# A change to a kernel

A Trainium2 kernel in raw Bass. Each change is traced through the code before it is run; then its result is given, and at the end why.

## The inputs

From the reference program:

~~~python
D_MODEL = 1024
BATCH = 1
SEQ = 256
DEPTH = 2
N_EVEN = (DEPTH + 1) // 2
N_ODD = DEPTH // 2
EPS = 1e-6
GRID_W = 64
MEM_LEN = 256
MEM_HEADS = 4
MEM_HEAD_DIM = 64
MEM_WIDTH = MEM_HEADS * MEM_HEAD_DIM
NA_HEADS = 12
NA_HEAD_DIM = 64
NA_WIDTH = NA_HEADS * NA_HEAD_DIM
NA_WIN_ROWS = 8
NA_WIN_COLS = 16
NA_QBLOCK = 16
NA_BAND = 32
GLA_HEADS = 4
GLA_DK = 96
GLA_DV = 192
GLA_KW = GLA_HEADS * GLA_DK
GLA_VW = GLA_HEADS * GLA_DV
GLA_GATE_RANK = 16
GLA_GATE_NORM = 16.0
GLA_CHUNK = 64
D_FF = 2816
N_EXPERTS = 8
TOP_K = 2
D_FF_EXPERT = 3584
MOE_BLOCK = 256
MIX_WIDTH = NA_WIDTH + MEM_WIDTH
EVEN_IN = 3 * NA_WIDTH + MEM_WIDTH
ODD_IN = 2 * GLA_KW + 2 * GLA_VW + 2 * GLA_GATE_RANK + MEM_WIDTH
kernel_name = "hybrid_natten_gla_moe_encoder"
_drawn_inputs = setup_inputs
def setup_inputs(seed: int = 0) -> dict:
    key = jax.random.key(seed)
    ks = iter(jax.random.split(key, 32))
    D = D_MODEL
    def nrm(shape, scale):
        return scale * jax.random.normal(next(ks), shape, jnp.float32)
    def gain(shape):
        return 1.0 + nrm(shape, 0.02)
    return {
        "x": nrm((BATCH, SEQ, D), 1.0),
        "mem": nrm((BATCH, MEM_LEN, D), 1.0),
        "even_norm1": gain((N_EVEN, D)),
        "even_w_in": nrm((N_EVEN, D, EVEN_IN), D ** -0.5),
        "even_rpb": nrm((N_EVEN, NA_HEADS, 2 * NA_WIN_ROWS - 1, 2 * NA_WIN_COLS - 1), 0.2),
        "even_w_out": nrm((N_EVEN, MIX_WIDTH, D), MIX_WIDTH ** -0.5),
        "even_norm2": gain((N_EVEN, D)),
        "even_w_gate": nrm((N_EVEN, D, D_FF), D ** -0.5),
        "even_w_up": nrm((N_EVEN, D, D_FF), D ** -0.5),
        "even_w_down": nrm((N_EVEN, D_FF, D), D_FF ** -0.5),
        "odd_norm1": gain((N_ODD, D)),
        "odd_w_in": nrm((N_ODD, D, ODD_IN), D ** -0.5),
        "odd_w_gk_fwd": nrm((N_ODD, GLA_GATE_RANK, GLA_KW), GLA_GATE_RANK ** -0.5),
        "odd_b_gk_fwd": nrm((N_ODD, GLA_KW), 0.1),
        "odd_w_gk_bwd": nrm((N_ODD, GLA_GATE_RANK, GLA_KW), GLA_GATE_RANK ** -0.5),
        "odd_b_gk_bwd": nrm((N_ODD, GLA_KW), 0.1),
        "odd_g_norm": gain((N_ODD, GLA_DV)),
        "odd_w_out": nrm((N_ODD, MIX_WIDTH, D), MIX_WIDTH ** -0.5),
        "odd_norm2": gain((N_ODD, D)),
        "odd_w_router": nrm((N_ODD, D, N_EXPERTS), D ** -0.5),
        "odd_w_gate": nrm((N_ODD, N_EXPERTS, D, D_FF_EXPERT), D ** -0.5),
        "odd_w_up": nrm((N_ODD, N_EXPERTS, D, D_FF_EXPERT), D ** -0.5),
        "odd_w_down": nrm((N_ODD, N_EXPERTS, D_FF_EXPERT, D), D_FF_EXPERT ** -0.5),
        "mem_norm": gain((D,)),
        "w_mem_kv": nrm((D, 2 * MEM_WIDTH), D ** -0.5),
        "final_norm": gain((D,)),
    }
def setup_inputs(seed=0):
    import zlib
    import numpy as np
    out = dict(_drawn_inputs(seed))
    spreads = {}
    factors = {'even_norm1': 2.964,
     'odd_b_gk_fwd': 17.678,
     'mem_norm': 8.0,
     'final_norm': 21.973,
     'even_norm2': 5.982,
     'odd_w_gk_fwd': 7.024,
     'odd_w_gk_bwd': 8.0,
     'odd_b_gk_bwd': 8.0,
     'odd_g_norm': 59.508,
     'odd_norm2': 8.0,
     'odd_norm1': 2.762}
    for name, (base, spread) in spreads.items():
        noise = np.random.default_rng([zlib.crc32(name.encode()), seed]).standard_normal(out[name].shape)
        drawn = base * np.exp(spread * noise) if base else spread * noise
        out[name] = __import__('jax').numpy.asarray(drawn.astype(out[name].dtype))
    for name, factor in factors.items():
        out[name] = (out[name] * factor).astype(out[name].dtype)
    return out
~~~

## The kernel

This version passes the check below. Parts that the changes do not touch are left out, as marked.

~~~python
from contextlib import ExitStack
import concourse.bass as bass
from concourse import mybir
ALU = mybir.AluOpType
ACT = mybir.ActivationFunctionType
F32 = mybir.dt.float32
F32R = mybir.dt.float32r
I32 = mybir.dt.int32
AX_X = mybir.AxisListType.X
P = 128
D = 1024
T = 256
TT = T // P
KD = D // P
EPS = 1e-6
HEAD = 64
# ... lines 17 to 23 left out
GH, DK, DV = 4, 96, 192
KW, VW = GH * DK, GH * DV
CH = 64
NCH = T // CH
RANK = 16
# ... lines 29 to 33 left out
CUT = 3
# ... lines 35 to 37 left out
FC = 512
# ... lines 39 to 50 left out
S_OUT0 = S_IN0 + N_IN0
S_FF = S_OUT0 + N_OUT
# ... lines 53 to 59 stand in the diff
def moe_pieces(j):
    found = []
# ... lines 62 to 80 left out
def mix_tile(item):
    return item // 2 if item < 16 else 6 + (item - 16) // 2
# ... lines 83 to 85 left out
    same = (i // CH) == (j // CH)
# ... lines 87 to 115 left out
def build(nc, col, tables, shifts, x, mem, gains, rpb, gate_aug, g_norm, router, mem_kv, even_in, even_out,
          even_gate, even_up, even_down, odd_in, odd_out, exp_gate, exp_up, exp_down, out):
    with ExitStack() as ctx:
        def sb(name, shape, dt=F32):
            return ctx.enter_context(nc.sbuf_tensor(name, shape, dt))
        def sem(name):
            return ctx.enter_context(nc.semaphore(name))
        ps = ctx.enter_context(nc.psum_tensor("ps", [P, 8, 512], F32))
# ... lines 124 to 128 left out
        xt_hi = sb("xt_hi", [P, KD, T], F32R)
        xt_lo = sb("xt_lo", [P, KD, T], F32R)
        hT_hi = sb("hT_hi", [P, 2, 512], F32R)
        hT_lo = sb("hT_lo", [P, 2, 512], F32R)
        gain = sb("gain", [P, D])
        cst = sb("cst", [P, max(a + n for a, n in col.values())])
        mkT = sb("mkT", [P, 2, T])
        mv = sb("mv", [P, 2, 256])
# ... lines 137 to 140 left out
        gnb = sb("gnb", [P, DV])
# ... lines 142 to 150 left out
        def take(n):
            a = top[0]
            top[0] += n
            assert top[0] <= ARENA, top[0]
            return arena[:, a:a + n]
# ... lines 156 to 158 left out
        ident, iota = const("ident"), const("iota")
# ... lines 160 to 170 left out
        qg = take(GH * T).rearrange("p (h t) -> p h t", h=GH)
        kg = take(GH * T).rearrange("p (h t) -> p h t", h=GH)
# ... lines 173 to 179 stand in the diff
        qe_at = top[0]
        qe = take(2 * GH * T).rearrange("p (d x) -> p d x", d=2)
# ... lines 182 to 184 left out
        decay = take(2 * GH * NCH).rearrange("p (d n) -> p d n", d=2)
        gss = take(3 * 2 * GH).rearrange("p (x n) -> p x n", x=3)
        junk = arena[:, qe_at - 2 * DV:qe_at].rearrange("p (b n) -> p b n", b=2)
# ... lines 188 to 199 stand in the diff
        silu_sb = take(2 * 512).rearrange("p (b n) -> p b n", b=2)
        hid = take(2 * 512).rearrange("p (b n) -> p b n", b=2)
        pick = take(TT * P).rearrange("p (t s) -> p t s", t=TT)
# ... lines 203 to 208 left out
        def moe_raw(j):
# ... lines 210 to 213 left out
            for where, i, halves in moe_pieces(j):
                pieces.append((at, flat[where][:, HALF * i:HALF * (i + halves)]))
                at += HALF * halves
            return pieces
# ... lines 218 to 224 stand in the diff
            return ps[:, 4 + (first_bank + 2 * c + t) % 4, :]
        top[0] = r_at
# ... lines 227 to 236 left out
        def STATE_PS(d, k):
            bank, place = ((0, 0), (1, 0), (0, 1))[k] if d == 0 else ((1, 1), (2, 0), (5, 0))[k]
# ... lines 239 to 241 left out
        hi_ready, lo_ready, slot_done = sem("hi_ready"), sem("lo_ready"), sem("slot_done")
        tables_in, rpb_in, mem_in, x_in, gain_in = (
            sem("tables_in"), sem("rpb_in"), sem("mem_in"), sem("x_in"), sem("gain_in"))
        gnorm_in, router_in, gate_w_in, stored = (
            sem("gnorm_in"), sem("router_in"), sem("gate_w_in"), sem("stored"))
        half_ready, zT_ones, at_zeroed = sem("half_ready"), sem("zT_ones"), sem("at_zeroed")
        sumsq_ready, eps_added, rstd_ready, xn_ready = (
            sem("sumsq_ready"), sem("eps_added"), sem("rstd_ready"), sem("xn_ready"))
        turned, xt_hi_ready, xt_lo_ready = sem("turned"), sem("xt_hi_ready"), sem("xt_lo_ready")
        kv_copied_a, kv_copied_v = sem("kv_copied_a"), sem("kv_copied_v")
        rp_zeroed, rp_parts, bias_mm, bias_ready = sem("rp_zeroed"), sem("rp_parts"), sem("bias_mm"), sem("bias_ready")
        in0_copied_a, in0_copied_v = sem("in0_copied_a"), sem("in0_copied_v")
        scores_done, scores_max, probs_exp, probs_ready, probs_turned, probsT_ready, heads_done = (
            sem("scores_done"), sem("scores_max"), sem("probs_exp"), sem("probs_ready"),
            sem("probs_turned"), sem("probsT_ready"), sem("heads_done"))
        mix_hi, mix_lo, out_bank, out_added = sem("mix_hi"), sem("mix_lo"), sem("out_bank"), sem("out_added")
# ... lines 258 to 265 stand in the diff
            sem("exps_done"), sem("diff_ready"), sem("qk_ready"))
        kd_exp, kd_ready, kd_turned, kdt_ready = (
            sem("kd_exp"), sem("kd_ready"), sem("kd_turned"), sem("kdt_ready"))
        state_done, states_ready, at_done, at_ready, o_done, o_squared, o_ms, o_rstd, o_ready = (
            sem("state_done"), sem("states_ready"), sem("at_done"), sem("at_ready"), sem("o_done"),
            sem("o_squared"), sem("o_ms"), sem("o_rstd"), sem("o_ready"))
        sgn_ready, o_turned = sem("sgn_ready"), sem("o_turned")
        rt_cut = sem("rt_cut")
# ... lines 274 to 287 left out
        def _(sp):
# ... lines 289 to 322 left out
            for c in range(FF_N + 1):
                if c < FF_N:
                    put(ff_slot("gate", c), g3[:, :, FF_W * c:FF_W * (c + 1)])
                    put(ff_slot("up", c), u3[:, :, FF_W * c:FF_W * (c + 1)])
                if c >= 1:
# ... lines 328 to 338 stand in the diff
            def expert_loads(base, e, count=UNIT_SLOTS, first_unit=False):
# ... lines 340 to 342 left out
                for c in range(NC):
                    for half in range(2):
                        cols = slice(FC * c, FC * (c + 1))
# ... lines 346 to 377 left out
        def _(act):
            cut = [0]
            def high_to(last):
                while cut[0] <= last:
                    n = cut[0]
                    w = slot_width(n)
                    if n < S_MOE:
                        act.wait_ge(landed[n % RAW], 16 * (n // RAW + 1))
                    else:
                        act.wait_ge(moe_land[n - S_MOE], 16)
                    if n >= CUT:
                        act.wait_ge(slot_done, n - CUT + 1)
                    act.activation(w_hi[:, n % CUT, 0:w], raw[:, n % RAW, 0:w], ACT.Copy).then_inc(hi_ready, 1)
                    cut[0] += 1
            def products(n):
                high_to(n + CUT)
                act.wait_ge(slot_done, n + 1)
            def mean_squares(i, src, pieces):
                for t, n in pieces:
                    cols = slice(512 * n, 512 * (n + 1))
# ... lines 398 to 405 left out
            def attention(first, n, s, pT, steps):
                for step in steps:
                    if step < n:
                        i = first + step
                        act.wait_ge(scores_max, i + 1)
                        for t in range(2):
                            act.activation(s[:, i % 3, t, :], s[:, i % 3, t, :], ACT.Exp,
                                           bias=stat[:, i, t, 0:1],
                                           accum_out=stat[:, i, t, 1:2]).then_inc(probs_exp, 1)
                    if 2 <= step < n + 2:
                        i = first + step - 2
# ... lines 417 to 428 stand in the diff
            high_to(0)
# ... lines 430 to 433 left out
            act.wait_ge(slot_done, 2)
            for b in range(2):
                act.activation(mkT[:, b, :], ps[:, 4 + b, 0:T], ACT.Copy).then_inc(kv_copied_a, 1)
# ... lines 437 to 463 left out
            for c in range(FF_N):
# ... lines 465 to 470 left out
                if c >= 2:
                    act.wait_ge(slot_done, ff_slot("down", c - 2) + 1)
                act.activation(hT_hi[:, c % 2, :], hid[:, c % 2, :], ACT.Copy).then_inc(ff_hi, 1)
            high_to(S_IN1 - 2 + CUT)
            for q, piece in enumerate(BY_TOKEN):
# ... lines 476 to 502 stand in the diff
            for i in range(4):
# ... lines 504 to 530 stand in the diff
                               ps[:, b, :].rearrange("p (k t) -> p k t", k=2), ACT.Copy).then_inc(mix_hi, 1)
            for i in range(GH):
                if i == GH - 1:
# ... lines 534 to 605 left out
        def _(pool):
# ... lines 607 to 609 left out
            def inverse_root(i, pieces):
                for t in range(TT):
# ... lines 612 to 616 left out
                    pool.tensor_tensor(rstd[:, k:k + 1], ss[:, k, 0:1], mhalf[:, 0:1], ALU.pow
                                       ).then_inc(rstd_ready, 1)
# ... lines 619 to 627 stand in the diff
                pool.wait_ge(o_squared, TT * (i + 1))
                k = slice(TT * i, TT * (i + 1))
                pool.tensor_scalar(gss[:, 1, k], gss[:, 0, k], 1.0 / DV, EPS, ALU.mult, ALU.add).then_inc(o_ms, 1)
# ... lines 631 to 635 left out
        def _(dve):
# ... lines 637 to 643 left out
            def low_to(last):
                while cut[0] <= last:
                    n = cut[0]
                    w = slot_width(n)
                    dve.wait_ge(hi_ready, n + 1)
                    dve.tensor_tensor(w_lo[:, n % CUT, 0:w], raw[:, n % RAW, 0:w],
                                      w_hi[:, n % CUT, 0:w].bitcast(F32), ALU.subtract).then_inc(lo_ready, 1)
                    cut[0] += 1
            def products(n):
                low_to(n + CUT)
                dve.wait_ge(slot_done, n + 1)
# ... lines 655 to 669 left out
            def attention(first, n, s, pairs0, steps):
                for step in steps:
                    if step < n:
                        i = first + step
                        dve.wait_ge(scores_done, i + 1)
                        if step >= 3:
                            dve.wait_ge(probs_turned, i - 2)
                        for t in range(2):
                            src = ps[:, score_bank(i), T * t:T * (t + 1)]
                            if i < NA_HEADS:
                                x0 = i * NDR + 2 - 2 * t
                                mark(dve.scalar_tensor_tensor(
                                    s[:, i % 3, t, :], src, float(HEAD) ** -0.5,
                                    bias[:, x0:x0 + ROWS, :].rearrange("p x c -> p (x c)"), ALU.mult, ALU.add))
                            else:
                                mark(dve.tensor_scalar(s[:, i % 3, t, :], src, float(HEAD) ** -0.5, None, ALU.mult))
                        settle()
                        dve.tensor_reduce(stat[:, i, :, 0], s[:, i % 3], AX_X, ALU.max,
                                          negate=True).then_inc(scores_max, 1)
                    if 1 <= step <= n:
                        i = first + step - 1
                        dve.wait_ge(probs_exp, 2 * i + 2)
                        mark(dve.reciprocal(stat[:, i, :, 2], stat[:, i, :, 1]))
                        settle()
                        for t in range(2):
                            dve.tensor_scalar(s[:, i % 3, t, :], s[:, i % 3, t, :], stat[:, i, t, 2:3], None,
                                              ALU.mult).then_inc(probs_ready, 1)
# ... lines 697 to 704 stand in the diff
                    for t in range(TT):
                        if t == 0:
                            dve.wait_ge(out_bank, banks + c + 1)
                        else:
                            dve.wait_ge(slot_done, slot0 + 2 * c + 2)
                        hs = h[:, t, 512 * c:512 * (c + 1)]
                        dve.tensor_tensor(hs, hs, out_ps(first_bank, c, t), ALU.add).then_inc(out_added, 1)
# ... lines 712 to 776 left out
            for q, (t, n) in enumerate(BY_TOKEN):
                if q < 3:
                    dve.wait_ge(ff_bank, q + 1)
                else:
                    dve.wait_ge(slot_done, S_IN1)
                hs = h[:, t, 512 * n:512 * (n + 1)]
# ... lines 783 to 833 stand in the diff
                for t in range(TT):
                    dve.scalar_tensor_tensor(o1[:, t, c], o_ps(i, t), gss[:, 2, TT * i + t:TT * i + t + 1],
                                             sg[:, t, c], ALU.mult, ALU.mult).then_inc(o_ready, 1)
# ... lines 837 to 840 left out
            for i in range(GH):
# ... lines 842 to 859 left out
                for half in range(2):
                    r = slice(CH * half, CH * (half + 1))
# ... lines 862 to 877 stand in the diff
                    dve.wait_ge(sgn_ready, 1)
# ... lines 879 to 972 left out
            with dve.Fori(0, n_more + E) as u:
# ... lines 974 to 1007 left out
                for n in range(2):
                    k = slice(4 * n, 4 * n + 4)
                    dve.wait_ge(y_hi_ready, u * 2 + (n + 1))
                    dve.tensor_tensor(y_lo[:, k, :], ps[:, 5 + n, :].rearrange("p (k t) -> p k t", k=4),
                                      y_hi[:, k, :].bitcast(F32), ALU.subtract).then_inc(y_lo_ready, 1)
                for q, (t, n) in enumerate(BY_HALF):
                    hs = h[:, t, 512 * n:512 * (n + 1)]
                    dve.wait_ge(scattered, u * 4 + (q + 1))
                    dve.scalar_tensor_tensor(hs, ps[:, q, :], u_wt[:, t, bass.ds(u, 1)], hs, ALU.mult, ALU.add
                                             ).then_inc(h_added, 1)
                low_unit(UNIT_SLOTS - 2 + CUT)
# ... lines 1019 to 1028 stand in the diff
            def part(pair, *idx):
                return [a[(slice(None),) + idx] for a in pair]
            xt = (xt_hi, xt_lo)
            hT = (hT_hi, hT_lo)
            def turn(i):
                for t in range(TT):
                    for k in range(KD):
                        if k % 4 == 0:
                            pe.wait_ge(xn_ready, 4 * i + 2 * t + k // 4 + 1)
                        o = T * (k % 2) + P * t
# ... lines 1039 to 1045 stand in the diff
                    pe.wait_ge(lo_ready, n + 1)
                    if fresh is not None:
                        pe.wait_ge(*fresh[half])
                    for g, (dst, form, tok, cols) in enumerate(groups):
                        if before_last is not None and half == 0 and g == len(groups) - 1:
                            before_last()
# ... lines 1052 to 1061 stand in the diff
            all_t = slice(0, T)
            tok = [slice(P * t, P * (t + 1)) for t in range(TT)]
            def norm_halves(i):
                return [(xt_lo_ready, 4 * i + 2), (xt_lo_ready, 4 * i + 4)]
            def attention(first, n, pT, q_of, k_of, v_of, pairs0, steps):
                ahead = 1 if first == 0 else 0
                for step in steps:
                    if step < n:
                        i = first + step
                        r = slice(HEAD * (i % 2), HEAD * (i % 2) + HEAD)
                        banks = 4 if first == 0 else 2
                        if step >= banks:
                            pe.wait_ge(scores_max, i - banks + 1)
                        for t in range(TT):
                            ins = pe.matmul(ps[:, score_bank(i), T * t:T * (t + 1)], q_of(i)[r, tok[t]], k_of(i)[r, :],
                                            start=True, stop=True)
                        ins.then_inc(scores_done, 1)
# ... lines 1079 to 1103 stand in the diff
                for g in range(g0, g1):
                    if g >= 2:
# ... lines 1106 to 1146 left out
            attention(*attention0, range(0, 2))
            project(S_IN0 + 8, gs, halves=range(1, 2))
# ... lines 1149 to 1159 stand in the diff
                if c < FF_N:
                    for kind in ("gate", "up"):
# ... lines 1162 to 1174 left out
                if c >= 1:
# ... lines 1176 to 1180 left out
                    for t in range(TT):
                        for half in range(2):
# ... lines 1183 to 1186 left out
                                           i == 0 and j == 0, i == FF_N - 1 and j == 1)
                            if i == FF_N - 1 and (t, half) != BY_TOKEN[-1]:
# ... lines 1189 to 1234 stand in the diff
                    for t in range(TT):
# ... lines 1236 to 1248 stand in the diff
                        n = k if d == 0 else 3 - k
                        r = slice(CH * (n % 2), CH * (n % 2) + CH)
# ... lines 1251 to 1253 left out
            def chunk_products(i):
                for t in range(TT):
                    for d in range(2):
# ... lines 1257 to 1263 stand in the diff
                pe.wait_ge(o_ready, TT * (b + 2))
                for k in (2 * b, 2 * b + 1):
                    for t in range(TT):
# ... lines 1267 to 1279 stand in the diff
                    state_products(i + 1)
                pe.wait_ge(states_ready, 2 * (i + 1))
# ... lines 1282 to 1286 left out
                for t in range(TT):
                    c0 = DV * t
                    pe.matmul(ps[:, 6 + i % 2, c0:c0 + DV], at[:, i % 2, t, :], v1[:, t, DV * i:DV * (i + 1)],
                              start=True, stop=False, skip_group_check=True)
                    for d in range(2):
                        for half in range(2):
# ... lines 1293 to 1295 left out
                            if 0 <= k <= 2:
                                ins = pe.matmul(ps[CH * half:CH * half + CH, 6 + i % 2, c0:c0 + DV],
                                                qe[0:DK, d, o:o + CH], state_bufs[i % 2][0:DK, d, k, :],
# ... lines 1299 to 1305 stand in the diff
            for k in range(KD):
                if k % 2 == 0:
# ... lines 1308 to 1432 left out
~~~

## The check

Each version is built for the chip and then run in the instruction-level simulator with its race detector on. The run must end, and the outputs must be finite and agree with the reference within bounds. A version can fail by a data race, a semaphore race, a deadlock, NaN or inf, wrong values, a read of memory that it has not written, or a refusal by the build. The simulator fills memory that was never written with NaN and refuses most reads of bytes that still belong to an earlier tile.

## Change 1, to the kernel above

~~~diff
--- before.py
+++ after.py
@@ -53,7 +53,9 @@
 S_IN1 = S_FF + N_FF
 S_OUT1 = S_IN1 + N_IN1
 S_MOE = S_OUT1 + N_OUT
-IN1_COLS = [(0, KW), (KW, KW)] + [(2 * KW + 384 * i, 384) for i in range(4)] + [(2 * KW + 2 * VW, 2 * RANK + 256)]
+IN1_COLS = ([(2 * KW + 2 * VW, 2 * RANK + 256), (0, KW), (KW, KW)]
+            + [(2 * KW + VW + 384 * i, 384) for i in range(2)] + [(2 * KW + 384 * i, 384) for i in range(2)])
+I_Z, I_Q, I_K, I_G, I_V = S_IN1, S_IN1 + 2, S_IN1 + 4, S_IN1 + 6, S_IN1 + 10
 BY_TOKEN = [(t, n) for t in range(TT) for n in range(2)]
 BY_HALF = [(t, n) for n in range(2) for t in range(TT)]
 BIAS_A, BIAS_B, BIAS_GROUPS = 4, 6, -(-GRID_W // 7)
@@ -173,7 +175,6 @@
         v1 = take(TT * VW).rearrange("p (t n) -> p t n", t=TT)
         sg = take(TT * VW).rearrange("p (t n) -> p t n", t=TT)
         qm1 = take(2 * T).rearrange("p (i t) -> p i t", i=2)
-        z_sb = take(TT * 32).rearrange("p (t n) -> p t n", t=TT)
         glog = take(2 * TT * KW).rearrange("p (d t n) -> p d t n", d=2, t=TT)
         kdt = glog
         bt = take(2 * GH * T).rearrange("p (d x) -> p d x", d=2)
@@ -188,12 +189,12 @@
         state_bufs = [states, arena[:, qe_at - 2 * GH * T:qe_at - 2 * GH * T + 6 * DV].rearrange(
             "p (d k n) -> p d k n", d=2, k=3)]
         top[0] = qe_at
-        s_b = take(3 * 2 * T).rearrange("p (b t m) -> p b t m", b=3, t=2)
         pT_b = states[:].rearrange("p d k n -> p (d k n)")[:, 0:4 * T].rearrange("p (b j q) -> p b j q", b=2, j=2)
         top[0] = ke_at
         gk_w = take(2 * KW)
-        zT = take(2 * T).rearrange("p (d t) -> p d t", d=2)
+        zT = take(T)
         xn_flat = xn[:].rearrange("p t d -> p (t d)")
+        s_b = xn_flat[:, 0:3 * 2 * T].rearrange("p (b t m) -> p b t m", b=3, t=2)
         o1 = xn_flat[:, 0:TT * VW].rearrange("p (t n) -> p t n", t=TT)
         at = xn_flat[:, TT * VW:TT * VW + 2 * TT * P].rearrange("p (b t s) -> p b t s", b=2, t=TT)
         top[0] = 0
@@ -218,7 +219,14 @@
         def cum_ps(d):
             return ps[0:DK, 6 - 2 * d:8 - 2 * d, :].rearrange("p b (n c) -> p (b n) c", c=CH)
         def score_bank(i):
-            return (0, 1, 6, 7)[i % 4] if i < 16 else i % 2
+            return (0, 1, 6, 7)[i % 4] if i < 16 else 4 + i % 2
+        def probs_bank(i):
+            return 2 + i % 2 if i < 16 else 6
+        def pair_bank(i):
+            return 4 + i // 2 % 2 if i < 16 else 3
+        def mix_dst(pair, i):
+            mem1 = (i - 16) // 2
+            return pair[0][:, mix_tile(i), :] if i < 16 else pair[1][:, 0, T * mem1:T * (mem1 + 1)]
         def o_ps(i, t):
             return ps[:, 6 + i % 2, DV * t:DV * (t + 1)]
         def out_ps(first_bank, c, t):
@@ -258,8 +266,8 @@
         ff_silu, ff_hid, ff_hi, ff_lo, ff_bank, ff_added = (
             sem("ff_silu"), sem("ff_hid"), sem("ff_hi"), sem("ff_lo"), sem("ff_bank"), sem("ff_added"))
         in1_copied_a, in1_copied_v = sem("in1_copied_a"), sem("in1_copied_v")
-        zT_done, zT_ready, gate_done, gate_abs, gate_exp, gate_ln, gate_ready = (
-            sem("zT_done"), sem("zT_ready"), sem("gate_done"), sem("gate_abs"), sem("gate_exp"),
+        gk_zeroed, zT_ready, gate_done, gate_abs, gate_exp, gate_ln, gate_ready = (
+            sem("gk_zeroed"), sem("zT_ready"), sem("gate_done"), sem("gate_abs"), sem("gate_exp"),
             sem("gate_ln"), sem("gate_ready"))
         cum_done, blast_ready, decay_ready, exps_done, diff_ready, qk_ready = (
             sem("cum_done"), sem("blast_ready"), sem("decay_ready"),
@@ -328,11 +336,14 @@
                     put(ff_slot("down", c - 1), d3[:, 2 * (c - 1):2 * c, :])
                 if c == 3:
                     next_gain(3)
+                    sp.wait_ge(gk_zeroed, 1)
+                    for d in range(2):
+                        cols = slice(KW * d, KW * (d + 1))
+                        sp.dma_start(gk_w[RANK * d:RANK * (d + 1), cols], gate_aug[0:RANK, cols]).then_inc(gate_w_in, 16)
+                    sp.dma_start(gk_w[2 * RANK:2 * RANK + 1, :], gate_aug[RANK:RANK + 1, :]).then_inc(gate_w_in, 16)
             for i, (c0, width) in enumerate(IN1_COLS):
                 halves(S_IN1 + 2 * i, odd_in, c0, width)
                 if i == 2:
-                    sp.wait_ge(ff_added, 4)
-                    sp.dma_start(gk_w[0:RANK + 1, :], gate_aug).then_inc(gate_w_in, 16)
                     next_gain(4)
             for c in range(2):
                 halves(S_OUT1 + 2 * c, odd_out, 512 * c, 512)
@@ -417,12 +428,12 @@
                         act.wait_ge(probs_turned, i + 1)
                         if step >= 4:
                             act.wait_ge(heads_done, i - 1)
-                        act.activation(pT[:, i % 2].rearrange("p j q -> p (j q)"), ps[:, 2 + i % 2, :],
+                        act.activation(pT[:, i % 2].rearrange("p j q -> p (j q)"), ps[:, probs_bank(i), :],
                                        ACT.Copy).then_inc(probsT_ready, 1)
                     if step >= 4 and step % 2 == 0:
                         i = first + step - 3
                         act.wait_ge(heads_done, i + 1)
-                        act.activation(xt_hi[:, mix_tile(i), :], ps[:, 4 + i // 2 % 2, 0:T],
+                        act.activation(mix_dst((xt_hi, hT_hi), i), ps[:, pair_bank(i), 0:T],
                                        ACT.Copy).then_inc(mix_hi, 1)
             act.wait_ge(mem_in, 16)
             mean_squares(0, mem_sb, BY_TOKEN)
@@ -476,27 +487,12 @@
                 act.wait_ge(ff_added, q + 1)
                 mean_squares(3, h, [piece])
             turned_high(3)
-            products(S_IN1 + 1)
-            for i in (0, 2):
-                act.activation(qg[0:DK, i, :], ps[0:DK, 4 + i, 0:T], ACT.Copy,
-                               scale=float(DK) ** -0.5).then_inc(in1_copied_a, 1)
-            products(S_IN1 + 3)
-            for i in (0, 2):
-                act.activation(kg[0:DK, i, :], ps[0:DK, i, 0:T], ACT.Copy).then_inc(in1_copied_a, 1)
-            for c in range(2):
-                products(S_IN1 + 4 + 2 * c + 1)
-                act.activation(v1[:, 0, 384 * c:384 * (c + 1)], ps[:, 4 + 2 * c, 0:384],
-                               ACT.Copy).then_inc(in1_copied_a, 1)
-            for c in range(2):
-                products(S_IN1 + 8 + 2 * c + 1)
-                for t in range(TT):
-                    act.activation(sg[:, t, 384 * c:384 * (c + 1)], ps[:, 2 * c + t, 0:384],
-                                   ACT.Silu).then_inc(in1_copied_a, 1)
-            products(S_IN1 + 12)
-            act.wait_ge(slot_done, S_IN1 + 14)
-            for t in range(TT):
-                act.activation(z_sb[:, t, :], ps[:, 4 + t, 0:32], ACT.Copy).then_inc(in1_copied_a, 1)
-            attention(16, 4, s_b, pT_b, range(0, 2))
+            def pair_of(x, bank):
+                return ps[0:DK, bank, :].rearrange("p (h t) -> p h t", h=2)
+            products(I_Z + 1)
+            act.activation(qm1.rearrange("p i t -> p (i t)"), ps[:, 5, :], ACT.Copy).then_inc(in1_copied_a, 1)
+            products(I_Q + 1)
+            act.activation(qg[0:DK, 0:2, :], pair_of(qg, 0), ACT.Copy, scale=float(DK) ** -0.5).then_inc(in1_copied_a, 1)
             for i in range(4):
                 act.wait_ge(gate_done, i + 1)
                 act.activation(glog[:, i // 2, i % 2, :], ps[:, 4 + i, 0:KW], ACT.Abs).then_inc(gate_abs, 1)
@@ -504,27 +500,42 @@
                 g = glog[:, i // 2, i % 2, :]
                 act.wait_ge(gate_abs, i + 1)
                 act.activation(g, g, ACT.Exp, scale=-1.0).then_inc(gate_exp, 1)
-            attention(16, 4, s_b, pT_b, range(2, 3))
             for i in range(4):
                 g = glog[:, i // 2, i % 2, :]
                 act.wait_ge(gate_exp, i + 1)
                 act.activation(g, g, ACT.Ln, bias=1.0).then_inc(gate_ln, 1)
-            attention(16, 4, s_b, pT_b, range(3, 6))
+            products(I_K + 1)
+            act.activation(kg[0:DK, 0:2, :], pair_of(kg, 2), ACT.Copy).then_inc(in1_copied_a, 1)
             for d in range(2):
-                if d == 1:
-                    attention(16, 4, s_b, pT_b, range(6, 7))
                 act.wait_ge(diff_ready, d + 1)
                 act.activation(bt[0:DK, d], bt[0:DK, d], ACT.Exp).then_inc(kd_exp, 1)
-            for d in (1, 0):
+            for d in range(2):
                 for dst, sign in ((qe, 1.0), (ke, -1.0)):
                     act.activation(dst[0:DK, d].rearrange("p (n c) -> p n c", c=CH), cum_ps(d), ACT.Exp,
                                    scale=sign).then_inc(exps_done, 1)
                 act.activation(decay[0:DK, d], blast[0:DK, d], ACT.Exp).then_inc(decay_ready, 1)
-                if d == 1:
-                    for i in range(4):
-                        act.wait_ge(kd_turned, i + 1)
-                        act.activation(kdt[:, i // 2, i % 2, :], ps[:, i, 0:KW], ACT.Copy).then_inc(kdt_ready, 1)
-            high_to(S_IN1 + 13 + CUT)
+            def gates_silu(c):
+                products(I_G + 2 * c + 1)
+                act.activation(sg[:, :, 384 * c:384 * (c + 1)], ps[:, 2 * c:2 * c + 2, 0:384],
+                               ACT.Silu).then_inc(in1_copied_a, 1)
+            gates_silu(0)
+            for d in range(2):
+                act.wait_ge(kd_turned, 2 * d + 2)
+                act.activation(kdt[:, d], ps[:, 4 + 2 * d:6 + 2 * d, 0:KW], ACT.Copy).then_inc(kdt_ready, 1)
+            gates_silu(1)
+            attention(16, 4, s_b, pT_b, range(0, 1))
+            high_to(I_V + CUT)
+            attention(16, 4, s_b, pT_b, range(1, 2))
+            act.wait_ge(slot_done, I_V + 2)
+            act.activation(v1[:, 0, 0:384], ps[:, 0, 0:384], ACT.Copy).then_inc(in1_copied_a, 1)
+            high_to(I_V + 1 + CUT)
+            attention(16, 4, s_b, pT_b, range(2, 3))
+            high_to(I_V + 2 + CUT)
+            attention(16, 4, s_b, pT_b, range(3, 4))
+            act.wait_ge(slot_done, I_V + 4)
+            act.activation(v1[:, 0, 384:768], ps[:, 2, 0:384], ACT.Copy).then_inc(in1_copied_a, 1)
+            attention(16, 4, s_b, pT_b, range(4, 7))
+            high_to(I_V + 3 + CUT)
             def heads_high(b):
                 act.wait_ge(o_turned, b + 1)
                 act.activation(xt_hi[:, 2 * b:2 * b + 2, :],
@@ -619,9 +630,13 @@
             inverse_root(0, BY_TOKEN)
             inverse_root(1, BY_TOKEN)
             inverse_root(2, BY_HALF)
+            pool.wait_ge(out_added, 4)
+            pool.wait_ge(rstd_ready, 6)
+            nc.gpsimd.memset(gk_w[0:2 * RANK], 0.0).then_inc(gk_zeroed, 1)
+            pool.wait_ge(gk_zeroed, 1)
+            nc.gpsimd.memset(zT[2 * RANK:2 * RANK + 1], 1.0).then_inc(zT_ones, 1)
+            pool.wait_ge(zT_ones, 1)
             inverse_root(3, BY_TOKEN)
-            pool.wait_ge(ff_added, 4)
-            nc.gpsimd.memset(zT[0:32], 1.0).then_inc(zT_ones, 1)
             pool.wait_ge(turned, 16)
             nc.gpsimd.memset(at, 0.0).then_inc(at_zeroed, 1)
             for i in range(GH):
@@ -697,8 +712,8 @@
                     if step >= 5 and step % 2 == 1:
                         i = first + step - 4
                         dve.wait_ge(mix_hi, pairs0 + step // 2 - 1)
-                        dve.tensor_tensor(xt_lo[:, mix_tile(i), :], ps[:, 4 + i // 2 % 2, 0:T],
-                                          xt_hi[:, mix_tile(i), :].bitcast(F32), ALU.subtract).then_inc(mix_lo, 1)
+                        dve.tensor_tensor(mix_dst((xt_lo, hT_lo), i), ps[:, pair_bank(i), 0:T],
+                                          mix_dst((xt_hi, hT_hi), i).bitcast(F32), ALU.subtract).then_inc(mix_lo, 1)
             def add_out(slot0, banks, first_bank):
                 for c in range(2):
                     low_to(slot0 + 2 * c + CUT)
@@ -783,51 +798,53 @@
                 dve.tensor_tensor(hs, hs, ps[:, 4 + 2 * t + n, :], ALU.add).then_inc(ff_added, 1)
             norm(3, h)
             turned_low(3)
-            products(S_IN1 + 1)
-            for i in (1, 3):
-                dve.tensor_scalar(qg[0:DK, i, :], ps[0:DK, 4 + i, 0:T], float(DK) ** -0.5, None,
-                                  ALU.mult).then_inc(in1_copied_v, 1)
-            products(S_IN1 + 3)
-            for i in (1, 3):
-                dve.tensor_copy(kg[0:DK, i, :], ps[0:DK, i, 0:T]).then_inc(in1_copied_v, 1)
-            for c in range(2):
-                products(S_IN1 + 4 + 2 * c + 1)
-                dve.tensor_copy(v1[:, 1, 384 * c:384 * (c + 1)], ps[:, 4 + 2 * c + 1, 0:384]).then_inc(in1_copied_v, 1)
-            products(S_IN1 + 11)
-            low_to(S_IN1 + 12 + CUT)
-            dve.wait_ge(slot_done, S_IN1 + 14)
-            for i in range(2):
-                dve.tensor_copy(qm1[:, i, :], ps[:, 6 + i, 0:T]).then_inc(in1_copied_v, 1)
-            dve.wait_ge(zT_done, 1)
-            dve.wait_ge(zT_ones, 1)
-            dve.tensor_copy(zT[0:RANK], ps[0:RANK, 4, :].rearrange("p (d t) -> p d t", d=2)).then_inc(zT_ready, 1)
-            attention(16, 4, s_b, 8, range(0, 3))
+            products(I_Z + 1)
+            dve.tensor_copy(zT[0:2 * RANK], ps[0:2 * RANK, 4, 0:T]).then_inc(zT_ready, 1)
+            products(I_Q + 1)
+            dve.tensor_scalar(qg[0:DK, 2:4, :], ps[0:DK, 1, :].rearrange("p (h t) -> p h t", h=2), float(DK) ** -0.5,
+                              None, ALU.mult).then_inc(in1_copied_v, 1)
             for i in range(4):
                 g = glog[:, i // 2, i % 2, :]
                 dve.wait_ge(gate_ln, i + 1)
                 dve.scalar_tensor_tensor(g, ps[:, 4 + i, 0:KW], 0.0, g, ALU.min, ALU.subtract
                                          ).then_inc(gate_ready, 1)
-            attention(16, 4, s_b, 8, range(3, 5))
-            def kd_times_k(d):
-                dve.wait_ge(kd_exp, d + 1)
-                dve.tensor_tensor(bt[0:DK, d], bt[0:DK, d], kg[0:DK].rearrange("p h t -> p (h t)"),
-                                  ALU.mult).then_inc(kd_ready, 1)
+            products(I_K + 1)
+            dve.tensor_copy(kg[0:DK, 2:4, :], ps[0:DK, 3, :].rearrange("p (h t) -> p h t", h=2)).then_inc(in1_copied_v, 1)
             for d in range(2):
-                if d == 1:
-                    attention(16, 4, s_b, 8, range(5, 8))
-                    kd_times_k(0)
                 dve.wait_ge(cum_done, 2 * d + 2)
                 dve.tensor_copy(blast[0:DK, d], cum_ps(d)[:, :, CH - 1 if d == 0 else 0]).then_inc(blast_ready, 1)
                 dve.wait_ge(blast_ready, d + 1)
                 dve.tensor_tensor(bt[0:DK, d].rearrange("p (n c) -> p n c", c=CH),
                                   blast[0:DK, d].unsqueeze(2).broadcast_to([DK, GH * NCH, CH]), cum_ps(d),
                                   ALU.subtract).then_inc(diff_ready, 1)
-            kd_times_k(1)
-            for d in (1, 0):
+            dve.wait_ge(in1_copied_a, 3)
+            for d in range(2):
+                dve.wait_ge(kd_exp, d + 1)
+                dve.tensor_tensor(bt[0:DK, d], bt[0:DK, d], kg[0:DK].rearrange("p h t -> p (h t)"),
+                                  ALU.mult).then_inc(kd_ready, 1)
+            for d in range(2):
                 for x, (dst, src) in enumerate(((qe, qg), (ke, kg))):
-                    dve.wait_ge(exps_done, 2 * (1 - d) + x + 1)
+                    dve.wait_ge(exps_done, 2 * d + x + 1)
                     dve.tensor_tensor(dst[0:DK, d], dst[0:DK, d], src[0:DK].rearrange("p h t -> p (h t)"),
                                       ALU.mult).then_inc(qk_ready, 1)
+            low_to(I_G + 3 + CUT)
+            attention(16, 4, s_b, 8, range(0, 1))
+            low_to(I_V + CUT)
+            dve.wait_ge(gnorm_in, 16)
+            sg8 = sg.rearrange("p t (h n) -> p (t h) n", n=DV)
+            dve.wait_ge(in1_copied_a, 5)
+            dve.tensor_tensor(sg8, sg8, gnb[:].unsqueeze(1).broadcast_to([P, TT * GH, DV]),
+                              ALU.mult).then_inc(sgn_ready, 1)
+            attention(16, 4, s_b, 8, range(1, 2))
+            dve.wait_ge(slot_done, I_V + 2)
+            dve.tensor_copy(v1[:, 1, 0:384], ps[:, 1, 0:384]).then_inc(in1_copied_v, 1)
+            low_to(I_V + 1 + CUT)
+            attention(16, 4, s_b, 8, range(2, 3))
+            low_to(I_V + 2 + CUT)
+            attention(16, 4, s_b, 8, range(3, 4))
+            dve.wait_ge(slot_done, I_V + 4)
+            dve.tensor_copy(v1[:, 1, 384:768], ps[:, 7, 0:384]).then_inc(in1_copied_v, 1)
+            attention(16, 4, s_b, 8, range(4, 8))
             def o_norm(i):
                 c = slice(DV * i, DV * (i + 1))
                 dve.wait_ge(o_rstd, i + 1)
@@ -862,16 +879,10 @@
                     for d, mask in enumerate((mask_f, mask_b)):
                         dve.copy_predicated(
                             at[r, i % 2, :, r], mask[r, r].unsqueeze(1).broadcast_to([CH, TT, CH]),
-                            ps[r, 3 + i % 2, P * d:P * (d + 1)].rearrange("p (t c) -> p t c", t=TT)
+                            ps[r, 4 - i % 2, P * d:P * (d + 1)].rearrange("p (t c) -> p t c", t=TT)
                         ).then_inc(at_ready, 1)
                         if d == 0:
                             dve.wait_ge(at_ready, 4 * i + 2 * half + 1)
-                if i == 0:
-                    dve.wait_ge(gnorm_in, 16)
-                    sg8 = sg.rearrange("p t (h n) -> p (t h) n", n=DV)
-                    dve.wait_ge(in1_copied_a, 12)
-                    dve.tensor_tensor(sg8, sg8, gnb[:].unsqueeze(1).broadcast_to([P, TT * GH, DV]),
-                                      ALU.mult).then_inc(sgn_ready, 1)
                 if i == 1:
                     low_to(S_IN1 + 13 + CUT)
                 if i >= 1:
@@ -1019,10 +1030,10 @@
             norm(5, h)
         @block.tensor
         def _(pe):
-            def mul3(dst, a, b, start, stop):
-                pe.matmul(dst, a[0], b[0], start=start, stop=False)
-                pe.matmul(dst, a[0], b[1], start=False, stop=False)
-                return pe.matmul(dst, a[1], b[0], start=False, stop=stop)
+            def mul3(dst, a, b, start, stop, shared=False):
+                pe.matmul(dst, a[0], b[0], start=start, stop=False, skip_group_check=shared)
+                pe.matmul(dst, a[0], b[1], start=False, stop=False, skip_group_check=shared)
+                return pe.matmul(dst, a[1], b[0], start=False, stop=stop, skip_group_check=shared)
             def slot(n, k):
                 w = slot_width(n)
                 return [a[:, n % CUT, 0:w].rearrange("p (k n) -> p k n", k=k) for a in (w_hi, w_lo)]
@@ -1039,7 +1050,12 @@
                         ins = pe.transpose(ps[:, k // 2, o:o + P], xn[:, t, P * k:P * (k + 1)], ident)
                         if t == 1 and k % 2 == 1:
                             ins.then_inc(turned, 1)
-            def project(n0, groups, fresh=None, bank_done=None, halves=range(2), before_last=None):
+            def tokens_of(k, tok):
+                return part(xt, k, tok)
+            def mixed_of(k, tok):
+                return part(xt, k, tok) if k < 6 else part(hT, 0, slice(T * (k - 6) + tok.start, T * (k - 6) + tok.stop))
+            def project(n0, groups, fresh=None, bank_done=None, halves=range(2), before_last=None, second=(),
+                        left=tokens_of):
                 for half in halves:
                     n = n0 + half
                     w = slot(n, 4)
@@ -1052,10 +1068,10 @@
                         for k4 in range(4):
                             k = 4 * half + k4
                             a = part(w, k4, cols)
-                            b = part(xt, k, tok)
+                            b = left(k, tok)
                             if form == "by token":
                                 a, b = b, a
-                            ins = mul3(dst, a, b, k == 0, k == KD - 1)
+                            ins = mul3(dst, a, b, k == 0 and g not in second, k == KD - 1, shared=bool(second))
                         if bank_done is not None and half == 1 and g < len(groups) - 1:
                             ins.then_inc(bank_done, 1)
                     ins.then_inc(slot_done, 1)
@@ -1079,25 +1095,27 @@
                     if 2 + ahead <= step < n + 2 + ahead:
                         i = first + step - 2 - ahead
                         pe.wait_ge(probs_ready, 2 * i + 2)
-                        if i >= first + 2:
+                        if first == 0 and i >= first + 2:
                             pe.wait_ge(probsT_ready, i - 1)
+                        if first == 16 and i >= first + 1:
+                            pe.wait_ge(probsT_ready, i)
                         s = s_a if first == 0 else s_b
                         for t in range(TT):
                             for j in range(2):
                                 o = T * j + P * t
-                                ins = pe.transpose(ps[:, 2 + i % 2, o:o + P], s[:, i % 3, t, P * j:P * (j + 1)],
+                                ins = pe.transpose(ps[:, probs_bank(i), o:o + P], s[:, i % 3, t, P * j:P * (j + 1)],
                                                    ident)
                         ins.then_inc(probs_turned, 1)
                     if step >= 3 + ahead:
                         i = first + step - 3 - ahead
                         r = slice(HEAD * (i % 2), HEAD * (i % 2) + HEAD)
                         pe.wait_ge(probsT_ready, i + 1)
-                        if first == 16 and i % 2 == 0:
-                            pe.wait_ge(gate_ready, (i - first) // 2 + 1)
-                        if i >= first + 4 and i % 2 == 0:
-                            pe.wait_ge(mix_lo, pairs0 + (i - first) // 2 - 1)
+                        if first == 0 and i >= 4 and i % 2 == 0:
+                            pe.wait_ge(mix_lo, pairs0 + i // 2 - 1)
+                        if first == 16 and i == 18:
+                            pe.wait_ge(mix_lo, pairs0 + 1)
                         for j in range(2):
-                            ins = pe.matmul(ps[r, 4 + i // 2 % 2, 0:T], v_of(i, j), pT[:, i % 2, j, :],
+                            ins = pe.matmul(ps[r, pair_bank(i), 0:T], v_of(i, j), pT[:, i % 2, j, :],
                                             start=(j == 0), stop=(j == 1))
                         ins.then_inc(heads_done, 1)
             def bias_products(g0, g1):
@@ -1149,11 +1167,11 @@
             pe.wait_ge(in0_copied_a, 10)
             pe.wait_ge(in0_copied_v, 10)
             attention(*attention0, range(2, 20))
-            def project_out(slot0, first_bank, fresh, before_last=None):
+            def project_out(slot0, first_bank, fresh, before_last=None, left=tokens_of):
                 for c in range(2):
                     project(slot0 + 2 * c, [(out_ps(first_bank, c, t), "by token", tok[t], slice(0, 512))
                                             for t in range(TT)], fresh=fresh if c == 0 else None,
-                            bank_done=out_bank, before_last=before_last if c == 0 else None)
+                            bank_done=out_bank, before_last=before_last if c == 0 else None, left=left)
             project_out(S_OUT0, 2, [(mix_lo, 4), (mix_lo, 8)])
             turn(2)
             for c in range(FF_N + 1):
@@ -1189,46 +1207,25 @@
                                 ins.then_inc(ff_bank, 1)
                     ins.then_inc(slot_done, 1)
             turn(3)
-            for part_i, b0 in ((0, 4), (1, 0)):
-                project(S_IN1 + 2 * part_i,
-                        [(ps[0:DK, b0 + i, 0:T], "by feature", all_t, slice(DK * i, DK * (i + 1)))
-                         for i in range(GH)], fresh=norm_halves(3) if part_i == 0 else None)
-            for c in range(4):
-                b0 = (4 + 2 * c) % 8
-                pe.wait_ge(in1_copied_a, 2 if c < 2 else 4)
-                pe.wait_ge(in1_copied_v, 2 if c < 2 else 4)
-                project(S_IN1 + 4 + 2 * c, [(ps[:, b0 + t, 0:384], "by token", tok[t], slice(0, 384))
-                                            for t in range(TT)])
-            pe.wait_ge(in1_copied_a, 6)
-            pe.wait_ge(in1_copied_v, 6)
-            project(S_IN1 + 12,
-                    [(ps[:, 4 + t, 0:2 * RANK], "by token", tok[t], slice(0, 2 * RANK)) for t in range(TT)]
-                    + [(ps[:, 6 + i, 0:T], "by feature", all_t, slice(32 + P * i, 32 + P * (i + 1)))
-                       for i in range(2)])
-            pe.wait_ge(in1_copied_a, 12)
-            pe.wait_ge(in1_copied_v, 8)
-            for d in range(2):
-                for t in range(TT):
-                    ins = pe.matmul(ps[0:RANK, 4, T * d + P * t:T * d + P * (t + 1)],
-                                    z_sb[:, t, RANK * d:RANK * (d + 1)], ident, start=True, stop=True)
-            ins.then_inc(zT_done, 1)
-            attention1 = (16, 4, pT_b, lambda i: qm1[:, (i - 16) // 2, :], lambda i: mkT[:, (i - 16) // 2, :],
-                          lambda i, j: mv[:, j, HEAD * (i - 16):HEAD * (i - 15)], 8)
-            attention(*attention1, range(0, 2))
+            project(I_Z, [(ps[0:2 * RANK, 4, 0:T], "by feature", all_t, slice(0, 2 * RANK))]
+                    + [(ps[:, 5, T * i:T * (i + 1)], "by feature", all_t, slice(32 + P * i, 32 + P * (i + 1)))
+                       for i in range(2)], fresh=norm_halves(3), second=(2,))
+            def by_head(n0, b0):
+                project(n0, [(ps[0:DK, b0 + i // 2, T * (i % 2):T * (i % 2 + 1)], "by feature", all_t,
+                              slice(DK * i, DK * (i + 1))) for i in range(GH)], second=(1, 3))
+            by_head(I_Q, 0)
             pe.wait_ge(zT_ready, 1)
-            pe.wait_ge(gate_w_in, 16)
+            pe.wait_ge(zT_ones, 1)
+            pe.wait_ge(in1_copied_a, 1)
+            pe.wait_ge(gate_w_in, 48)
             for i in range(4):
                 d, t = i // 2, i % 2
-                pe.matmul(ps[:, 4 + i, 0:KW], zT[0:RANK + 1, d, tok[t]], gk_w[0:RANK + 1, KW * d:KW * (d + 1)],
+                pe.matmul(ps[:, 4 + i, 0:KW], zT[0:2 * RANK + 1, tok[t]], gk_w[0:2 * RANK + 1, KW * d:KW * (d + 1)],
                           start=True, stop=True).then_inc(gate_done, 1)
-            attention(*attention1, range(2, 4))
+            by_head(I_K, 2)
             pe.wait_ge(gate_ready, 4)
             for i in range(4):
                 d = i // 2
-                if i == 2:
-                    attention(*attention1, range(4, 7))
-                if i >= 2:
-                    pe.wait_ge(mix_lo, 9 + i - 2)
                 tri = const("tri_f" if d == 0 else "tri_b")
                 for hh in range(2):
                     hd = 2 * (i % 2) + hh
@@ -1236,13 +1233,33 @@
                         ins = pe.matmul(ps[0:DK, 6 - 2 * d + i % 2, T * hh + P * t:T * hh + P * (t + 1)],
                                         glog[:, d, t, DK * hd:DK * (hd + 1)], tri, start=True, stop=True)
                 ins.then_inc(cum_done, 1)
+            def by_token(n0, banks, halves=range(2)):
+                project(n0, [(ps[:, banks[t], 0:384], "by token", tok[t], slice(0, 384)) for t in range(TT)],
+                        halves=halves)
+            pe.wait_ge(in1_copied_a, 2)
+            pe.wait_ge(in1_copied_v, 1)
+            by_token(I_G, (0, 1))
+            pe.wait_ge(exps_done, 4)
             for i in range(4):
                 d, t = i // 2, i % 2
                 pe.wait_ge(kd_ready, d + 1)
                 for hd in range(GH):
                     o = T * hd + P * t
-                    ins = pe.transpose(ps[:, i, DK * hd:DK * (hd + 1)], bt[0:DK, d, o:o + P], ident[0:DK, 0:DK])
+                    ins = pe.transpose(ps[:, 4 + i, DK * hd:DK * (hd + 1)], bt[0:DK, d, o:o + P], ident[0:DK, 0:DK])
                 ins.then_inc(kd_turned, 1)
+            pe.wait_ge(in1_copied_a, 3)
+            pe.wait_ge(in1_copied_v, 2)
+            by_token(I_G + 2, (2, 3))
+            attention1 = (16, 4, pT_b, lambda i: qm1[:, (i - 16) // 2, :], lambda i: mkT[:, (i - 16) // 2, :],
+                          lambda i, j: mv[:, j, HEAD * (i - 16):HEAD * (i - 15)], 8)
+            pe.wait_ge(kdt_ready, 2)
+            attention(*attention1, range(0, 1))
+            pe.wait_ge(in1_copied_a, 5)
+            for c, banks in enumerate(((0, 1), (2, 7))):
+                for half in range(2):
+                    by_token(I_V + 2 * c, banks, halves=range(half, half + 1))
+                    attention(*attention1, range(2 * c + half + 1, 2 * c + half + 2))
+            attention(*attention1, range(5, 7))
             def state_products(i):
                 for d in range(2):
                     for k in range(3):
@@ -1257,7 +1274,7 @@
                         for half in range(2):
                             o = T * i + P * t + CH * half
                             c0 = P * d + CH * t
-                            ins = pe.matmul(ps[CH * half:CH * half + CH, 3 + i % 2, c0:c0 + CH],
+                            ins = pe.matmul(ps[CH * half:CH * half + CH, 4 - i % 2, c0:c0 + CH],
                                             ke[0:DK, d, o:o + CH], qe[0:DK, d, o:o + CH], start=True, stop=True)
                 ins.then_inc(at_done, 1)
             def turn_heads(b):
@@ -1267,13 +1284,16 @@
                         o = T * (k % 2) + P * t
                         ins = pe.transpose(ps[:, b, o:o + P], o1[:, t, P * k:P * (k + 1)], ident)
                 ins.then_inc(o_turned, 1)
-            pe.wait_ge(kdt_ready, 4)
+            pe.wait_ge(in1_copied_a, 7)
+            pe.wait_ge(in1_copied_v, 4)
             state_products(0)
             pe.wait_ge(qk_ready, 4)
             chunk_products(0)
             for i in range(GH):
                 if i + 1 < GH:
-                    if i >= 1:
+                    if i == 0:
+                        pe.wait_ge(mix_lo, 10)
+                    else:
                         pe.wait_ge(at_ready, 4 * i)
                     chunk_products(i + 1)
                     pe.wait_ge(states_ready, 2 * (i + 1))
@@ -1299,7 +1319,7 @@
                                                 start=False, stop=True, skip_group_check=True)
                 ins.then_inc(o_done, 1)
             turn_heads(1)
-            project_out(S_OUT1, 0, [(mix_lo, 12), (mix_lo, 13)], before_last=lambda: turn_heads(2))
+            project_out(S_OUT1, 0, [(mix_lo, 12), (mix_lo, 13)], before_last=lambda: turn_heads(2), left=mixed_of)
             turn(4)
             pe.wait_ge(rt_cut, 2)
             pe.wait_ge(xt_hi_ready, 20)
~~~

### Trace

1. The hunks, in order.
- `IN1_COLS` is reordered: z+mem-q (288 wide), q, k, two gate pieces, two v pieces. Names `I_Z..I_V` = S_IN1 + 0, 2, 4, 6, 10 (S below).
- Arena: `z_sb` is gone, `zT` becomes `take(T)`, and `s_b` moves to `xn_flat[:, 0:1536]`.
- `score_bank` for i>=16 is 4+i%2. New `probs_bank` (6), `pair_bank` (3), `mix_dst` (hT, column T*mem1).
- Semaphores: `gk_zeroed` in, `zT_done` out.
- SP: three `gk_w` DMAs at FF c==3, `gate_w_in` to 48.
- ACT, Pool, DVE: new order of the odd input copies, gates, decays and attention; new memsets; the sg product moves; the `at` bank is 4-i%2.
- PE: `second`, `left`, `shared`; the odd projections, gates, cumulative sums, turns and attention are reordered.

2. Columns. The old list placed v at 2KW+384i for i=0,1 and the gate at i=2,3, which is 2KW+VW+384(i-2). The new indices 3,4 are the gate and 5,6 are v, so slots S+6..9 are gate and S+10..13 are v. They match `I_G` and `I_V`. `slot_width` is left out. The only odd width, 288, now stands first.

3. Does `start=False` on a group's first matmul read stale sums? In `project(I_Z...)` group 1 writes bank 5 columns 0:256 with start at k=0. Group 2 takes columns 256:512 without start. By the Trainium skill's PSUM page, the start matmul clears the bits of the whole bank over the written quadrants. Group 2 therefore overwrites at its first matmul and then adds. Both cover 128 partitions. In `by_head`, heads 0,1 share a bank and heads 2,3 the next; `second=(1, 3)`, and all have 96 partitions. Group 0's later matmuls have no start, so no clearing follows. Half 1 only adds. This is correct.

4. Gate weights. Pool zeroes `gk_w[0:32]` after `out_added` 4 and `rstd_ready` 6 (three roots, two each). SP waits `gk_zeroed` and then loads rows 0:16 with columns 0:384, rows 16:32 with columns 384:768, and row 32 whole: 3*16 = 48. zT rows 0:32 come from DVE and row 32 from Pool; PE waits `zT_ready`, `zT_ones` and 48. With K=33, the zero blocks remove the other direction and row 32 adds the bias.
Do the bytes still belong to FF data? silu and hid fill arena columns 0:2048, while `ke_at` lies after qg, kg, v1, sg and more. The even attention ended before `out_added` 4. Does SP hang at c==3? Pool's wait needs only norm 2, which precedes the FF. No cycle.

5. First banks. `project(I_Z)` writes 4,5 after `xt_lo_ready` 14 and 16, hence after DVE's `ff_added` reads. Q takes 0,1 after the turn banks were read. The gate matmuls write 4..7: bank 4 is freed by `zT_ready`, bank 5 by `in1_copied_a` 1. K takes 2,3. Cumulative sums write 6,7 and then 4,5 after `gate_ready` 4, which follows both Abs and the DVE read of each bank.

6. ACT against DVE on the cumulative banks. DVE reads d=0 and d=1 and increments `diff_ready` to 1 and 2. ACT waits for 2 before its first `cum_ps` read, so no pair collides. `bt*kg` waits `in1_copied_a` 3 (qm1, qg, kg). DVE's own half of kg was written before the `blast_ready` instruction whose increment DVE waits on, and the VectorE queue is strict FIFO. `exps_done` order is qe0, ke0, qe1, ke1, matching `2 * d + x + 1`.

7. ACT counts: qm1 1, qg 2, kg 3, silu 4 and 5, v1 6 and 7. DVE counts: qg 1, kg 2, v1 3 and 4. PE's gate banks 0,1 wait a 2, v 1; banks 2,3 wait a 3, v 2. V banks 0,1 and 2,7 follow a 5; bank 7 was last read by the kdt copy, covered by `kdt_ready` 2. kd turns write 4..7 after `exps_done` 4.

8. Do the cut queues deadlock? After `products(I_K + 1)` both engines have cut to S+8. PE can run slots 6,7. ACT's `gates_silu(0)` cuts to S+10, needing slot_done S+8. DVE's `low_to(I_G + 3 + CUT)` ends at S+12, fed by `gates_silu(1)`, which needs slot_done S+10. PE needs only lo up to S+9 for that, and DVE produces lo in order. It closes.
Then ACT step 0 meets PE step 0. `high_to(I_V + CUT)` (S+13) needs slot_done S+11, which is PE's V half 0 and comes before PE step 1. `I_V+1+CUT` needs S+12, before PE step 2. `I_V+2+CUT` needs S+13, before PE step 3. S+16 needs S+14, before PE step 4. DVE's low_to calls trail by one each, and PE never needs a slot beyond those already cut.

9. Attention steps. Step 2: PE scores head 18 after `scores_max` 17 and turns head 16 after `probs_ready` 34. Step 3: turning head 17 needs `probsT_ready` 17, given by ACT step 2 after `probs_turned` 17. Pair head 16 goes to bank 3, whose silu read is count 5. Step 4: ACT reuses pT half 0 after `heads_done` 17, then waits 18 and writes mix_hi 9. Step 5: DVE makes mix_lo 9 and PE head 18 waits exactly 9. PE turns head 19 first, needing `probs_ready` 40 (DVE step 4) and `probsT_ready` 19 (ACT step 4), both available. Steps 6 and 7 give mix_hi and mix_lo 10. No cycle.

10. `s_b` in xn: 3*2*256 = 1536 = TT*VW, so `at` begins behind it. The first write follows `scores_done` 17, behind turn(3) on PE. The first o1 write follows o results, behind PE's last s_b turn. pT_b lies in states; state results come from PE after the last pair matmul.

11. The mem heads go to hT. The last FF reads of hT precede them on PE. `mixed_of` reads T*(k-6) for k = 6,7, matching `T * mem1`. Later `heads_high` writes to xt follow `o_turned`, after V. Whether an expert prefetch piece lands in hT is left out (`flat`).

12. Final banks. `state_products(0)` uses 0,1,2,5: v copies waited by a 7 and v 4, and scores 17 and 19 read before `probs_ready` 40. `chunk_products(0)` writes bank 4 (head 18 read) and chunk 1 writes bank 3 after mix_lo 10. DVE reads `4 - i % 2`, the same formula. o_ps 6 follows `probsT_ready` 20; bank 7 follows v 4. The sg product waits a 5, after both silus.

13. No fault is found. The riskiest new access is the single bank 3 for both mem pairs and then chunk 1. It is closed by `mix_lo, pairs0 + 1` and `mix_lo, 10`. What remains is hidden lines that might still use an old count or hT. The forecast is a pass.

Verdict before the run: it passes the check (chance of passing: 80 in 100).

### Result

The version passed the check. It also gave the right result on a Trainium2 chip.

## Why change 1 passed

A near version failed with a data race:

~~~text
RaceCondition: Serialization hazard (Pool instruction with Q7 core 0 writing SBUF partitions 32-47 then Pool instruction with Q7 core 2 writing SBUF partitions 32-47): the earlier instruction is Pool instruction #21 and engine Pool is only synchronized with Pool instructions through #20 when the current instruction issues; two Q7 cores both reading, or both writing, the same 16 SBUF partitions at the same time can corrupt data and hang the Pool engine (seen on trn2 hardware). Make the Pool engine wait for the earlier instruction's completion before it issues the current one.
Earlier instruction:
[cut]
~~~

From that version to this one:

~~~diff
--- before.py
+++ after.py
@@ -636,4 +636,5 @@
             pool.wait_ge(gk_zeroed, 1)
             nc.gpsimd.memset(zT[2 * RANK:2 * RANK + 1], 1.0).then_inc(zT_ones, 1)
+            pool.wait_ge(zT_ones, 1)
             inverse_root(3, BY_TOKEN)
             pool.wait_ge(turned, 16)
~~~

The easiest place to break is the Pool queue around `nc.gpsimd.memset(zT[2 * RANK:2 * RANK + 1], 1.0)`. Its operand starts at partition 32, and cores are counted from the operand's start, so core 0 writes in the group 32-47. `inverse_root(3, BY_TOKEN)` follows; its visible `pool.tensor_tensor(rstd[:, k:k + 1], ...)` spans partitions from 0, where core 2 serves 32-47. The Trainium skill's GPSIMD page says consecutive Pool instructions are no barrier between the cores.

`pool.wait_ge(zT_ones, 1)` keeps the two apart. The near version differs only by lacking that line. Its message names core 0 then core 2, both writing 32-47, with Pool synchronized only through #20 when #21 is the earlier instruction. #21 is the zT memset: it is the only visible Pool write that starts at partition 32, it directly follows the wait on `gk_zeroed`, and the added line waits on the semaphore it raises. The second instruction is not printed, since the message is cut and lines of `inverse_root` are left out. The message supplies the deciding rule: two cores both reading, or both writing, the same 16 partitions must be kept apart, here by a completion wait (an explicit drain would serve too); it names partitions, not addresses.

On the other side, `pool.wait_ge(rstd_ready, 6)` orders the earlier roots, whose core 2 writes 32-47, before the memset, and `pool.wait_ge(gk_zeroed, 1)` orders the `gk_w` memset. The old kernel needed no such wait here: `memset(zT[0:32], 1.0)` starts at partition 0, so the same cores served the same partitions as in its full-height neighbours.

The trace in hindsight. The forecast was right. No step decided it on the real risk: step 4 follows the memsets only to their PE and SP consumers, and step 13 names bank 3 as the riskiest access. The partition-32 start and the Pool neighbours were never examined, so the trace would have read the near version the same way.

Step 8 is false in "DVE's low_to calls trail by one each": both engines reach S+13, S+14 and S+15 after attention steps 0, 1 and 2; only S+16 comes later on DVE, at `if i == 1`. The other recounted waits hold.

Steps 2 and 11 left `slot_width` and `flat` open on unprinted lines; the pass shows neither broke this run.

To carry over. When a change adds a Pool instruction whose operand starts at a partition other than 0, work out which Q7 core serves each group of 16 partitions in it and in its Pool neighbours, and look for a completion wait or an explicit drain on both sides wherever different cores both read, or both write, one group.
